# A change to a kernel

A Trainium2 kernel in raw Bass. Each change is traced through the code before it is run; then its result is given, and at the end why.

## The inputs

From the reference program:

~~~python
D_MODEL = 1024
BATCH = 1
SEQ = 256
DEPTH = 2
HEAD_DIM = 64
N_HEADS = D_MODEL // HEAD_DIM
D_FF = 4 * D_MODEL
DECAY_LORA = 64
AAA_LORA = 64
GATE_LORA = 160
N_SHIFT_MIX = 6
BLOCK_Q = 128
N_A_LAYERS = DEPTH // 2
N_B_LAYERS = DEPTH - N_A_LAYERS
NORM_EPS = 1e-6
GN_EPS = 64e-5
N_MIXERS = 2
NEG = -1e30
D_FF_2 = 4 * D_MODEL
RET_HEADS = 4
RET_DK = D_MODEL // RET_HEADS
RET_DV = 2 * RET_DK
RET_CHUNK = 128
RET_THETA = 10000.0
RET_IN = 2 * RET_HEADS * RET_DK + 2 * RET_HEADS * RET_DV
MOBA_HEADS = 8
MOBA_DH = D_MODEL // MOBA_HEADS
MOBA_BLOCK = 256
MOBA_TOPK = 3
MOBA_QCHUNK = 8
ROPE_THETA = 500000.0
ROPE_DIM = MOBA_DH // 4
MOBA_IN = 3 * MOBA_HEADS * MOBA_DH
_drawn_inputs = setup_inputs
def setup_inputs(seed=0):
    out = dict(first_inputs(seed))
    for name, value in second_inputs(seed + 1).items():
        if name != "x":
            out[name + "_2"] = value
    return out
def setup_inputs(seed=0):
    import zlib
    import numpy as np
    out = dict(_drawn_inputs(seed))
    spreads = {}
    factors = {'rwkv_w1': 8.0,
     'rwkv_w2': 8.0,
     'rwkv_a0': 2.977,
     'rwkv_a1': 3.052,
     'rwkv_a2': 3.171,
     'rwkv_k_k': 4.025,
     'rwkv_lnx_w': 2.787,
     'rwkv_lnx_b': 5.155,
     'kv_norm_g': 2.99,
     'k_norm_g': 5.84,
     'attn_norm_g': 5.918,
     'q_norm_g': 6.089,
     'ln_mlp_post_1_2': 2.787,
     'ln_mix_post_1_2': 2.904}
    for name, (base, spread) in spreads.items():
        noise = np.random.default_rng([zlib.crc32(name.encode()), seed]).standard_normal(out[name].shape)
        drawn = base * np.exp(spread * noise) if base else spread * noise
        out[name] = __import__('jax').numpy.asarray(drawn.astype(out[name].dtype))
    for name, factor in factors.items():
        out[name] = (out[name] * factor).astype(out[name].dtype)
    return out
~~~

## The kernel

This version passes the check below. Parts that the changes do not touch are left out, as marked.

~~~python
from contextlib import ExitStack
import numpy as np
import concourse.bass as bass
from concourse import mybir
F32 = mybir.dt.float32
F32R = mybir.dt.float32r
ACT = mybir.ActivationFunctionType
ALU = mybir.AluOpType
AXX = mybir.AxisListType.X
P = 128
D = 1024
T = 256
FF = 4096
MT = T // P
KT = D // P
RAW_RING, SPLIT_RING = 4, 2
UK, UN = 4, 512
NH = 16
HD = 64
# ... lines 20 to 25 left out
GEMMS = [("k", 8, 2), ("v", 8, 2), ("r", 8, 2), ("rwo", 8, 2), ("mlp0", 0, 0),
         ("fk", 8, 2), ("fq", 8, 2), ("fv", 8, 2), ("fo", 8, 2), ("mlp1", 0, 0),
         ("rq", 8, 2), ("rk", 8, 2), ("rv", 8, 4), ("rg", 8, 4), ("reo", 16, 2), ("mlp2", 0, 0),
         ("mq", 8, 2), ("mk", 8, 2), ("mv", 8, 2), ("mo", 8, 2), ("mlp3", 0, 0)]
READER = {"r": "act", "k": "act", "v": "act", "rwo": "sum", "fk": "act", "fv": "act", "fq": "act",
# ... lines 31 to 50 left out
U0, CHUNK0, READ_COUNT, UNITS = plan()
# ... lines 52 to 55 left out
TURNS = [("rwkv", "rwkv_norm_g", 8, True, 0), ("rwo", None, 8, False, 0), ("mlp0", "mlp_norm_g0", 8, True, 0),
         ("kv", "kv_norm_g", 8, True, 0), ("attn", "attn_norm_g", 8, False, 1), ("fo", None, 8, False, 0),
# ... lines 58 to 60 left out
TI = {t[0]: i for i, t in enumerate(TURNS)}
# ... lines 62 to 71 left out
TURNED0, SPLIT0, NORM0 = turn_counts()
RESIDUALS = {"rwkv": 0, "mlp0": 4, "kv": 8, "mlp1": 12, "ret": 16, "mlp2": 20, "moba": 24, "mlp3": 28}
ROOTS = {"rwkv": 0, "kv": 1, "ret": 2, "moba": 3}
FEEDS = ("rwo", "mlp0", "kv", "attn", "mlp1", "ret", "mlp2", "moba", "mlp3")
def turn_bank(name, b):
    return (6, 7, 4, 5)[b] if name in FEEDS else 4 + b % 4
def constants():
# ... lines 79 to 94 left out
    c["head_spread"] = (i[:, None] == (32 * (h // 2 % 4) + 2 * (h // 8) + h % 2)[None, :]).astype(f)
# ... lines 96 to 118 left out
def build(nc, a, out):
    with ExitStack() as ctx:
        def sb(name, shape, dt=F32):
            return ctx.enter_context(nc.sbuf_tensor(name, shape, dt))
        def sem(name):
            return ctx.enter_context(nc.semaphore(name))
        X = sb("X", [P, MT, D])
        raw = sb("raw", [P, RAW_RING, UK, UN])
        whi = sb("whi", [P, SPLIT_RING, UK, UN], F32R)
# ... lines 128 to 133 stand in the diff
        small = sb("small", [P, 128])
        att_nmax = sb("att_nmax", [P, 4, MT])
        att_sum = sb("att_sum", [P, NH, MT])
        ret_sums = sb("ret_sums", [P, RET_H * MT])
        NA = 24320
        arena = sb("arena", [P, NA])
        psum = [ctx.enter_context(nc.psum_tensor(f"bank{i}", [P, 512], F32)) for i in range(8)]
# ... lines 141 to 197 left out
        YQS = [raw[:, 2, 0], raw[:, 2, 0]] + [at(10496, UN)] * 2
        LNROW = raw[:, 3].rearrange("p (i k) n -> p i (k n)", i=2)
        ones, mids = at(24064, P), small[:, 104:120].unsqueeze(2)
        SPREAD = at(23040, KT, P)
        fK, fKP, fV, fQ = at(0, KT, T), at(8240, NH, T), at(12336, MT, D), at(14384, KT, T)
        fSQ, negc, frn = at(16432, KT, T), at(18480, T), at(18736, T)
# ... lines 204 to 210 stand in the diff
        rQ, rK = at(1536, RET_H, 2, T), at(7168, RET_H, 2, T)
        rV, rG = at(9216, MT, 2 * D), at(13312, MT, 2 * D)
        rA, rB = [at(17408 + 512 * i, 2, T) for i in range(2)], [at(18432 + 512 * i, 2, T) for i in range(2)]
        rPT = [at(o, 384) for o in (19456, 19840, 17408, 17792)]
        RET_BANK = [4, 6, 0, 2]
        POST = at(20224, 2, D)
# ... lines 217 to 229 left out
        lnrow_in, fox_in, ret_in, moba_in = sem("lnrow_in"), sem("fox_in"), sem("ret_in"), sem("moba_in")
        post_in, out_done = sem("post_in"), sem("out_done")
        ss_done, ms_done, sd_done, rstd_done, xn_ready = (sem(n) for n in (
            "ss_done", "ms_done", "sd_done", "rstd_done", "xn_ready"))
# ... lines 234 to 244 left out
        lw_ready, centred, exps_ready, sq_ready, sums_ready, sums_ms, sums_sd, rn_ready, rn_spread, spread_read = (
            sem(n) for n in ("lw_ready", "centred", "exps_ready", "sq_ready", "sums_ready", "sums_ms", "sums_sd",
                             "rn_ready", "rn_spread", "spread_read"))
# ... lines 248 to 264 left out
        wf_hi, wf_lo, f_prod, f_z, f_abs, f_ln, negc_ready, zeroed, bias_in = (sem(n) for n in (
            "wf_hi", "wf_lo", "f_prod", "f_z", "f_abs", "f_ln", "negc_ready", "zeroed", "bias_in"))
# ... lines 267 to 320 left out
        def _(act):
            done = [0]
            def hi_unit(u):
# ... lines 324 to 326 left out
                act.activation(whi[:, u % SPLIT_RING], raw[:, u % RAW_RING], ACT.Copy).then_inc(hi_done, 1)
            def hi_upto(n):
                while done[0] < min(n, UNITS):
                    hi_unit(done[0])
                    done[0] += 1
# ... lines 332 to 341 left out
            def root(name):
                act.wait_ge(ms_done, ROOTS[name] + 1)
                act.activation(norm_sd, norm_v, ACT.Sqrt).then_inc(sd_done, 1)
            def norm_first():
# ... lines 346 to 348 left out
                act.wait_ge(rstd_done, 1)
                for f in range(2):
                    s = slice(f * UN, (f + 1) * UN)
                    act.activation(XN[:, 1, s], X[:, 1, s], ACT.Copy, scale=norm_rstd[:, 1:2]).then_inc(xn_act, 1)
            def fetch(func):
                act.activation(small[:, 0:1], eps_col, func)
            def turn_hi(name, banks=None):
                i = TI[name]
                _, g, kt, _, half = TURNS[i]
                for b in banks or range(kt // 2):
                    act.wait_ge(turned, TURNED0[i] + b + 1)
                    if name == "attn":
                        act.wait_ge(turned_lo, SPLIT0[TI["kv"]] + b + 1)
# ... lines 362 to 384 left out
            def by_token(dst, func=ACT.Copy):
                return lambda n, j, b: act.activation(dst[:, j, n * UN:(n + 1) * UN], b[:, :], func,
                                                      scale=norm_rstd[:, j:j + 1])
            def mlp(i, after):
                b, name, t0 = U0[f"mlp{i}"], f"mlp{i}", 4 * MLP_STEPS * i
                def low_half(t):
# ... lines 391 to 396 left out
                    act.activation(UPL[:, t % 4], psum[up_bank(t)][:, T:2 * T], ACT.Copy).then_inc(up_low, 1)
                def hidden_hi(t):
                    act.wait_ge(square_done, t0 + t + 1)
                    act.activation(XH[:, KT + t % 8], HID[:, t % 4], ACT.Copy).then_inc(h_hi, 1)
# ... lines 401 to 422 left out
            def post_norm(i, u_of, bank0):
                for n in range(2):
# ... lines 425 to 427 left out
                    for m in range(MT):
# ... lines 429 to 436 left out
                        if n:
                            act.wait_ge(pms_done, 2 * i + m + 1)
                            act.activation(post_sd[:, m:m + 1], post_ms[:, m:m + 1], ACT.Sqrt, scale=1.0 / D,
                                           bias=norm_w[:, m:m + 1] if i % 2 else eps_col).then_inc(psd_done, 1)
            def head_squares(i, src):
                act.activation(KKSQ if i == 0 else fSQ, src, ACT.Square).then_inc(sq_ready, 1)
            def head_roots(i):
                act.wait_ge(sums_ms, i + 1)
                r = rn if i == 0 else frn
                act.activation(r, r, ACT.Sqrt).then_inc(sums_sd, 1)
            def attention(a0, heads, L, E, PT, name):
                for h in range(heads + 1):
                    if h < heads:
# ... lines 450 to 452 left out
                        for m in range(MT):
                            c0, c1 = (0, P) if m == 0 else (P, 3 * P)
                            ins = act.activation(E[:, h % 2, c0:c1], L[:, h % 2, c0:c1], ACT.Exp,
                                                 bias=att_nmax[:, h % 4, m:m + 1],
# ... lines 457 to 460 left out
                    if h >= 1:
# ... lines 462 to 465 left out
                        act.activation(PT[:, g % 2], psum[2 + g % 2][:, 0:384], ACT.Copy).then_inc(pt_ready, 1)
# ... lines 467 to 476 left out
            for b in range(4):
# ... lines 478 to 480 left out
                act.activation(XH[:, 2 * b:2 * b + 2], XM[0][:, 2 * b:2 * b + 2], ACT.Copy).then_inc(first_hi, 1)
            def mix_to_hi(order, half):
                act.wait_ge(mixed, order)
                act.activation(XH[:, half * KT:(half + 1) * KT], XM[order % 2], ACT.Copy).then_inc(mix_hi, 1)
# ... lines 485 to 503 left out
            for q, (dst, bias) in enumerate(((sT, "w0"), (aT, "a0"))):
                for b in range(4):
                    act.wait_ge(lora2, 4 * q + b + 1)
                    for j in range(2):
                        ins = act.activation(dst[:, 2 * b + j], bank_kt(4 + b)[:, j], ACT.Sigmoid,
                                             bias=gain(bias, 2 * b + j))
                    ins.then_inc(lora2_read, 1)
                if q == 0:
                    act.wait_ge(lora2_read, 4)
                    act.wait_ge(mix_lo, 2)
                    act.activation(lwT, sT, ACT.Copy, scale=-float(np.exp(-0.5))).then_inc(lw_ready, 1)
            head_roots(0)
            hi_upto(U0["r"] + 1)
            act.wait_ge(centred, 1)
            act.activation(E1, Lx, ACT.Exp).then_inc(exps_ready, 1)
            act.activation(E2, Lx, ACT.Exp, scale=-1.0).then_inc(exps_ready, 1)
            act.activation(state_scale, state_scale, ACT.Exp).then_inc(scale_ready, 1)
            read_chunk("v", 1, by_token_plain(V))
            hi_upto(U0["r"] + 3)
            act.wait_ge(spread_read, 4)
            for b in range(4):
                act.wait_ge(lora2, 8 + b + 1)
                act.activation(G[:, b // 2, (b % 2) * UN:(b % 2 + 1) * UN], psum[4 + b][:, :], ACT.Copy)\
# ... lines 527 to 529 left out
            hi_upto(U0["r"] + 4)
            def corner(c):
                for f in range(2):
                    act.wait_ge(first_masked, 2 * c + f + 1)
                    act.activation(MB[:, f], psum[4 + f][:, :].rearrange("p (h s) -> p h s", h=KT), ACT.Copy)\
                        .then_inc(beta_ready, 1)
                for f in range(2):
                    act.wait_ge(corner_prod, 2 * c + f + 1)
                    act.activation(X2[0:HD, f], psum[f][0:HD, :].rearrange("p (h s) -> p h s", h=KT), ACT.Copy)\
# ... lines 539 to 543 left out
            def norm_root(r):
                act.wait_ge(gn_ms, r + 1)
                act.activation(gn_var, gn_var, ACT.Sqrt).then_inc(gn_sd, 1)
# ... lines 547 to 549 left out
            for c in range(2):
# ... lines 551 to 554 left out
                for i in range(5):
                    for f in range(2):
                        act.wait_ge(half_prod, 10 * c + 2 * i + f + 1)
                        act.activation(PM[c][:, f], psum[4 + f][:, :].rearrange("p (h s) -> p h s", h=KT), ACT.Copy)\
# ... lines 559 to 561 left out
                    if c == 0 and i == 4:
                        hi_upto(U0["rwo"] + 2)
# ... lines 564 to 567 left out
                for f in range(2):
                    act.wait_ge(p1_prod, 2 * c + f + 1)
                    act.activation(X2[HD:P, f], psum[4 + f][HD:P, :].rearrange("p (h s) -> p h s", h=KT), ACT.Copy)\
                        .then_inc(p1_ready, 1)
                for f in range(2):
                    act.wait_ge(doubled, 10 * c + 8 + f + 1)
                    act.activation(PM[c][HD:P, f], TT_[HD:P, f], ACT.Copy).then_inc(t22_ready, 1)
                for f in range(2):
                    act.wait_ge(t12_prod, 2 * c + f + 1)
                    act.activation(PM[c][0:HD, f], psum[6 + f][0:HD, :].rearrange("p (h s) -> p h s", h=KT),
                                   ACT.Copy, scale=-1.0).then_inc(t12_ready, 1)
                if c == 0:
                    act.wait_ge(bonus_sum, 1)
                    act.activation(rn, psum[7][:, 0:T], ACT.Copy).then_inc(bonus_copied, 1)
                for g in range(4):
                    G_ = 4 * c + g
                    act.wait_ge(rhs_prod, G_ + 1)
                    act.activation(SR[g % 2], psum[4][:, 0:256], ACT.Copy, scale=-1.0).then_inc(rhs_ready, 1)
                    if c == 0 and g == 0:
                        act.wait_ge(bonus_turned, 1)
                        for q in range(2):
                            act.activation(
                                bonus[:, q * NH:(q + 1) * NH].rearrange("p (b j f) -> p j b f", b=2, j=4),
                                psum[7][:, T + q * P:T + (q + 1) * P].rearrange("p (j w) -> p j w", j=4)[:, :, 0:4]
                                .rearrange("p j (b f) -> p j b f", b=2), ACT.Copy).then_inc(bonus_read, 1)
                    if c == 0:
                        act.wait_ge(keys_turned, g + 1)
                        act.activation(KB, psum[6][:, :].rearrange("p (h s) -> p h s", h=4), ACT.Copy)\
# ... lines 596 to 599 left out
                    act.activation(SA[g % 2], psum[4][:, 256:512], ACT.Copy).then_inc(sa_ready, 1)
                    act.wait_ge(y_prod, G_ + 1)
                    act.activation(Y[:, c, g * 256:(g + 1) * 256], psum[5][:, 0:256], ACT.Copy).then_inc(y_ready, 1)
# ... lines 603 to 608 left out
            hi_upto(U0["rwo"] + 3)
            turn_hi("rwo", (2, 3))
            hi_upto(U0["rwo"] + 4 + 1)
            turn_hi("mlp0", (0, 1))
            hi_upto(U0["rwo"] + 4 + 2)
            turn_hi("mlp0", (2, 3))
            mlp(0, "kv")
            turn_hi("kv", (2, 3))
            hi_upto(U0["fk"] + 3)
            turn_hi("attn")
            read_chunk("fk", 0, by_feature(fK))
            hi_upto(U0["fk"] + 4)
            for q in range(4):
                square("kv", q)
            hi_upto(U0["fk"] + 5)
            fetch(ACT.Sqrt)
            root("kv")
            read_chunk("fk", 1, by_feature(fK))
# ... lines 627 to 651 stand in the diff
            hi_upto(U0["fo"] + 4 + 1)
            turn_hi("mlp1", (0, 1))
            hi_upto(U0["fo"] + 4 + 2)
            turn_hi("mlp1", (2, 3))
            fetch(ACT.Sqrt)
            mlp(1, "ret")
# ... lines 658 to 663 left out
            hi_upto(U0["rv"])
            act.wait_ge(rstd_done, NORM0[TI["ret"]] + 1)
# ... lines 666 to 669 left out
            def head_rms(h):
# ... lines 671 to 675 left out
                act.activation(ret_sums[:, 2 * h:2 * h + 2], ret_sums[:, 2 * h:2 * h + 2], ACT.Sqrt).then_inc(ret_sd, 1)
            fetch(ACT.Sqrt)
            hi_upto(U0["reo"] + 2)
# ... lines 679 to 683 left out
            hi_upto(U0["reo"] + 3)
# ... lines 685 to 687 left out
            hi_upto(U0["mlp2"] + 2)
            turn_hi("mlp2", (2, 3))
            mlp(2, None)
            act.wait_ge(rstd_done, NORM0[TI["mlp2"]] + 1)
            post_norm(1, lambda n: U0["mlp2"] + MLP_UNITS - 1 + n, 2)
            turn_hi("moba", (0, 1))
            hi_upto(U0["mq"] + 2)
# ... lines 695 to 697 left out
            hi_upto(U0["mq"] + 3)
            root("moba")
            hi_upto(U0["mv"] + 2)
            act.wait_ge(rstd_done, NORM0[TI["moba"]] + 1)
            read_chunk("mv", 0, by_token(mV))
            fetch(ACT.Exp)
            read_chunk("mv", 1, by_token(mV))
            attention(NH, MOBA_H, mL, mE, mPT, "mo")
# ... lines 706 to 708 left out
            hi_upto(U0["mlp3"] + 2)
            turn_hi("mlp3", (2, 3))
            mlp(3, None)
            act.wait_ge(rstd_done, NORM0[TI["mlp3"]] + 1)
            post_norm(3, lambda n: U0["mlp3"] + MLP_UNITS - 1 + n, 2)
        @block.vector
        def _(dve):
            done = [0]
            steps = [0]
            def step(ins):
                steps[0] += 1
                ins.then_inc(dve_step, 1)
                dve.wait_ge(dve_step, steps[0])
            def lo_unit(u):
                dve.wait_ge(hi_done, u + 1)
                dve.tensor_tensor(wlo[:, u % SPLIT_RING], raw[:, u % RAW_RING],
                                  whi[:, u % SPLIT_RING].bitcast(F32), ALU.subtract).then_inc(lo_done, 1)
            def lo_upto(n):
                while done[0] < min(n, UNITS):
                    lo_unit(done[0])
                    done[0] += 1
            def stats(name):
                n = NORM0[TI[name]]
                dve.wait_ge(ss_done, 4 * (n + 1))
                step(dve.tensor_tensor(norm_ms, norm_ss[:, :, 0], norm_ss[:, :, 1], ALU.add))
                last = dve.tensor_scalar(norm_v, norm_ms, 1.0 / D, NORM_EPS, ALU.mult, ALU.add)
# ... lines 735 to 737 left out
                else:
                    step(last)
# ... lines 740 to 743 left out
                else:
                    if name == "kv":
# ... lines 746 to 748 left out
                last.then_inc(rstd_done, 1)
                dve.wait_ge(rstd_done, n + 1)
# ... lines 751 to 755 left out
            def turn_lo(name, banks=None):
                i = TI[name]
                _, g, kt, _, half = TURNS[i]
                for b in banks or range(kt // 2):
# ... lines 760 to 762 left out
                    if g is None:
                        dve.tensor_tensor(XL[:, k:k + 2], src, XH[:, k:k + 2].bitcast(F32), ALU.subtract)\
                            .then_inc(turned_lo, 1)
                        continue
                    for j in range(2):
                        ins = dve.scalar_tensor_tensor(XL[:, k + j], src[:, j], gain(g, 2 * b + j),
                                                       XH[:, k + j].bitcast(F32), ALU.mult, ALU.subtract)
                    ins.then_inc(turned_lo, 1)
            def residual_chunks(name, after):
                for n in range(2):
# ... lines 773 to 778 left out
                    for m in range(MT):
                        x = X[:, m, n * UN:(n + 1) * UN]
                        dve.tensor_tensor(x, x, psum[(g % 2) * 2 + m][:, :], ALU.add).then_inc(residual, 1)
            def mlp(i, after):
# ... lines 783 to 810 left out
                if after:
                    for n in range(2):
# ... lines 813 to 816 left out
                        for m in range(MT):
                            x = X[:, m, n * UN:(n + 1) * UN]
                            dve.scalar_tensor_tensor(x, psum[2 + 2 * n + m][:, :], norm_w[:, m:m + 1], x,
                                                     ALU.mult, ALU.add).then_inc(residual, 1)
# ... lines 821 to 845 left out
            def head_means(i, scale, eps):
                r, bank = (rn, 0) if i == 0 else (frn, 4)
                dve.wait_ge(sums_ready, i + 1)
                dve.tensor_scalar(r, psum[bank][:, 0:T], scale, eps, ALU.mult, ALU.add).then_inc(sums_ms, 1)
# ... lines 850 to 855 left out
            def head_sums(i, scale, eps):
                head_means(i, scale, eps)
                head_inverses(i)
# ... lines 859 to 871 left out
            def attention(a0, heads, scale, L, CAUSAL, dh, O, name):
                per = 512 // (MT * dh)
                for h in range(heads + 4):
                    if h < heads:
# ... lines 876 to 878 left out
                        dve.scalar_tensor_tensor(L[:, h % 2], psum[h % 2][:, 0:384], scale, CAUSAL,
                                                 ALU.mult, ALU.add).then_inc(masked, 1)
# ... lines 881 to 905 left out
            def mix_to_lo(j, order, half):
                dve.wait_ge(mix_hi, j)
                s = slice(half * KT, (half + 1) * KT)
                dve.tensor_tensor(XL[:, s], XM[order % 2], XH[:, s].bitcast(F32), ALU.subtract).then_inc(mix_lo, 1)
            def first_to_lo(b):
                dve.wait_ge(first_hi, b + 1)
                s = slice(2 * b, 2 * b + 2)
                dve.tensor_tensor(XL[:, s], XM[0][:, s], XH[:, s].bitcast(F32), ALU.subtract).then_inc(first_lo, 1)
# ... lines 914 to 958 left out
            dve.tensor_tensor(Lx, Lx, mids.broadcast_to((P, 2 * KT, LW)), ALU.subtract).then_inc(centred, 1)
# ... lines 960 to 962 left out
            for b in range(4):
                dve.wait_ge(rn_spread, b + 1)
                dve.tensor_tensor(kkT[:, b:KT:4], KKR[:, b:KT:4], bank_kt(4 + b), ALU.mult).then_inc(spread_read, 1)
            lo_upto(10)
            dve.wait_ge(spread_read, 4)
# ... lines 968 to 978 left out
            dve.scalar_tensor_tensor(kT, sqT, 1.0, kT, ALU.add, ALU.mult).then_inc(prepared, 1)
# ... lines 980 to 988 left out
            def prepare(c):
# ... lines 990 to 992 left out
                for f in range(2):
                    dve.wait_ge(turn_prod, 2 * c + f + 1)
                    step(dve.tensor_tensor(TI_[:, f], bank8(6 + f), eight(0), ALU.mult))
                    dve.tensor_tensor(TI_[:, f], TI_[:, f], eight(1), ALU.add).then_inc(ti_ready, 1)
# ... lines 997 to 999 left out
            def level(c, i, work):
                for f in range(2):
# ... lines 1002 to 1004 left out
                    dve.tensor_tensor(TI_[rows, f], TI_[rows, f], bank8(6 + f)[rows], ALU.subtract).then_inc(inv_doubled, 1)
# ... lines 1006 to 1008 left out
                    else:
                        dve.wait_ge(step_prod, 2 * c + f + 1)
                        dve.tensor_tensor(TT_[:, f], TT_[:, f], bank8(f), ALU.subtract).then_inc(doubled, 1)
# ... lines 1012 to 1030 left out
            def group_norm(r, part):
                y2 = Y[:, r // 2, (r % 2) * UN:(r % 2 + 1) * UN]
                y = y2.rearrange("p (h d) -> p h d", h=8)
                if part == 0:
                    dve.wait_ge(y_ready, 2 * r + 2)
                    step(dve.tensor_reduce(gn_mean, y, AXX, ALU.add))
                    step(dve.tensor_scalar(gn_mean, gn_mean, 1.0 / HD, None, ALU.mult))
                elif part == 1:
                    dve.tensor_tensor(y, y, gn_mean.unsqueeze(2).broadcast_to((P, 8, HD)), ALU.subtract)\
                        .then_inc(y_centred, 1)
                elif part == 2:
                    dve.wait_ge(y_squared, r + 1)
                    step(dve.tensor_reduce(gn_var, YQS[r].rearrange("p (h d) -> p h d", h=8), AXX, ALU.add))
                    dve.tensor_scalar(gn_var, gn_var, 1.0 / HD, GN_EPS, ALU.mult, ALU.add).then_inc(gn_ms, 1)
                elif part == 3:
                    dve.wait_ge(gn_sd, r + 1)
                    step(dve.reciprocal(gn_var, gn_var))
                    step(dve.tensor_tensor(y, y, gn_var.unsqueeze(2).broadcast_to((P, 8, HD)), ALU.mult))
                elif part == 4:
                    dve.wait_ge(gate_ready, r + 1)
                    step(dve.tensor_tensor(y2, y2, G[:, r // 2, (r % 2) * UN:(r % 2 + 1) * UN], ALU.mult))
                else:
                    v = W[:, (r % 2) * UN:(r % 2 + 1) * UN] if r >= 2 else V[:, 0, r * UN:(r + 1) * UN]
                    dve.tensor_tensor(y2, y2, v, ALU.add)\
# ... lines 1055 to 1107 left out
            residual_chunks("rwo", "mlp0")
            lo_upto(U0["mlp0"] + 2)
            turn_lo("mlp0", (2, 3))
            mlp(0, "kv")
            lo_upto(U0["fk"] + 3)
            turn_lo("attn")
# ... lines 1114 to 1123 stand in the diff
                for j in range(2):
                    p = b + 4 * j
                    for f in range(2):
                        s = slice(f * HD, (f + 1) * HD)
# ... lines 1128 to 1144 stand in the diff
                    p = b + 4 * j
                    for f in (1, 0):
                        s = slice(f * HD, (f + 1) * HD)
# ... lines 1148 to 1158 stand in the diff
            lo_upto(U0["mlp1"] + 2)
            turn_lo("mlp1", (2, 3))
            mlp(1, "ret")
            stats("ret")
            lo_upto(U0["rq"] + 3)
            dve.wait_ge(ret_in, 16 * 3)
            dve.wait_ge(row_ready, 1)
            dve.tensor_tensor(rCOS, psum[6][:, 0:T], rCOS, ALU.mult)
            step(dve.tensor_tensor(rSIN, psum[6][:, 0:T], rSIN, ALU.mult))
            cos2 = rCOS.unsqueeze(1).broadcast_to((P, 2, T))
            sin2 = rSIN.unsqueeze(1).broadcast_to((P, 2, T))
            for i, (name, dst) in enumerate((("rq", rQ), ("rk", rK))):
                for n in range(2):
# ... lines 1172 to 1175 left out
                    for j in range(2):
# ... lines 1177 to 1182 left out
                        dve.tensor_tensor(dst[:, h, 0], rA[s][:, 0], rB[s][:, 1], ALU.subtract)
                        dve.tensor_tensor(dst[:, h, 1], rB[s][:, 0], rA[s][:, 1], ALU.add).then_inc(rotated, 1)
# ... lines 1185 to 1194 left out
            def head_norm(h):
                dve.wait_ge(ret_ss, 2 * h + 2)
                s = ret_sums[:, 2 * h:2 * h + 2]
                dve.tensor_scalar(s, s, 1.0 / RET_DV, NORM_EPS, ALU.mult, ALU.add).then_inc(ret_ms, 1)
                dve.wait_ge(ret_sd, h + 1)
                step(dve.reciprocal(s, s))
# ... lines 1201 to 1231 left out
            step(dve.tensor_copy(mRB, psum[6][:, 0:T]))
# ... lines 1233 to 1241 left out
            def rope(i, name, src, b):
# ... lines 1243 to 1246 left out
                step(dve.tensor_tensor(mTMP[0:ROPE], bank_kt(4 + b)[0:ROPE],
                                       mSIN[0:ROPE].unsqueeze(1).broadcast_to((ROPE, 2, T)), ALU.mult))
                step(dve.tensor_tensor(mTMP2[0:ROPE], x, mCOS[0:ROPE].unsqueeze(1).broadcast_to((ROPE, 2, T)),
                                       ALU.mult))
                dve.tensor_tensor(x, mTMP[0:ROPE], mTMP2[0:ROPE], ALU.add).then_inc(roped, 1)
# ... lines 1252 to 1262 left out
            attention(NH, MOBA_H, MOBA_D ** -0.5, mL, mCAUSAL, MOBA_D, mO, "mo")
# ... lines 1264 to 1270 left out
        def _(pool):
            pool.wait_ge(const_in, 16 * (len(CONST_KEEP) - 2))
            pool.wait_ge(sums_ready, 1)
            pool.dma_start(SPREAD0.rearrange("p k f -> p (k f)"), a["head_spread"]).then_inc(spread_in, 16)
# ... lines 1275 to 1286 left out
            def gate(r):
# ... lines 1288 to 1290 left out
                bs = bonus[:, c * NH + (r % 2) * 8:c * NH + (r % 2) * 8 + 8]
# ... lines 1292 to 1299 left out
                pool.tensor_tensor(w, w, LNROW[:, 1, cols], ALU.add).then_inc(pool_step, 1)
# ... lines 1301 to 1316 left out
            level_masks(1)
            for r in range(1, 4):
                gate(r)
            pool.wait_ge(h_lo, 4 * MLP_STEPS)
            pool.dma_start(wf.rearrange("p k n -> p (k n)"), a["wf"]).then_inc(fox_in, 16)
            pool.dma_start(fbias[0:NH, :], a["f_bias"]).then_inc(fox_in, 16)
# ... lines 1323 to 1335 stand in the diff
                pool.dma_start(dst, a[n]).then_inc(ret_in, 16)
            for i in range(2):
                pool.dma_start(POST[:, i], a[ROWS[2 + i]].partition_broadcast(P)).then_inc(post_in, 16)
            pool.wait_ge(h_lo, 12 * MLP_STEPS)
            for n, dst, k in (("rope_cos", mCOS, ROPE), ("rope_sin", mSIN, ROPE), ("rope_swap", mSWAP, P),
                              ("causal", mCAUSAL, P)):
# ... lines 1342 to 1346 left out
        def _(pe):
            def turn(name, src, banks=None):
                i = TI[name]
# ... lines 1350 to 1388 left out
            def chunk(name, n, form, half=0, kts=KT, ready=None, mid=None, by_rows=False):
                g = CHUNK0[name] + n
                if g >= 2 and READ_COUNT[g - 2][0] != "sum":
                    who, c = READ_COUNT[g - 2]
                    pe.wait_ge(acc_read[who], c)
                for kg in range(kts // UK):
                    u = U0[name] + n * (kts // UK) + kg
                    pe.wait_ge(lo_done, u + 1)
                    s = u % SPLIT_RING
                    for k in range(UK):
                        kt = kg * UK + k
                        if ready is not None and n == 0 and kt % 2 == 0:
                            ready(kt // 2)
                        if mid is not None and kt == mid[0]:
                            mid[1]()
                        if by_rows and kg == kts // UK - 1:
                            break
                        first, last = kt == 0, kt == kts - 1
                        x = half * KT + kt
                        if form == "token":
                            for m in range(MT):
                                ins = passes(psum[(g % 2) * 2 + m][:, :], (XH, XL), (whi, wlo),
                                             (slice(None), x, slice(m * P, (m + 1) * P)),
                                             (slice(None), s, k), first, last)
                        else:
                            for f in range(UK):
                                o = psum[(g % 2) * 2 + f // 2][:, (f % 2) * T:(f % 2 + 1) * T]
                                ins = passes(o, (whi, wlo), (XH, XL),
                                             (slice(None), s, k, slice(f * P, (f + 1) * P)),
                                             (slice(None), x), first and f % 2 == 0, last and f % 2 == 1)
                    if by_rows and kg == kts // UK - 1:
                        for m in range(MT):
                            for k in range(UK):
                                x = half * KT + kg * UK + k
                                ins = passes(psum[(g % 2) * 2 + m][:, :], (XH, XL), (whi, wlo),
                                             (slice(None), x, slice(m * P, (m + 1) * P)),
                                             (slice(None), s, k), False, k == UK - 1)
                            if m == 0:
                                ins.then_inc(half_done, 1)
                    ins.then_inc(unit_used, 1)
            def split_ready(name, fed=True):
                def ready(b):
                    if b == 1 and not fed:
                        feed(name, 1)
                    pe.wait_ge(turned_lo, SPLIT0[TI[name]] + b + 1)
                return ready
            def mlp(i, after):
                b, name, t0 = U0[f"mlp{i}"], f"mlp{i}", 4 * MLP_STEPS * i
                def up(u, j, kg):
                    pe.wait_ge(lo_done, u + 1)
                    for f in range(UK):
# ... lines 1440 to 1445 left out
                        for k2 in range(0, UK, 2):
                            kt = kg * UK + k2
                            if t == 0:
                                pe.wait_ge(turned_lo, SPLIT0[TI[name]] + kt // 2 + 1)
                            cols = slice(f * P, (f + 1) * P)
                            for e in range(2):
                                pe.matmul(bank[:, :], whi[:, u % SPLIT_RING, k2 + e, cols],
                                          XHL[:, kt + e].rearrange("p h t -> p (h t)"), start=(kt + e == 0), stop=False)
# ... lines 1454 to 1484 left out
            def head_sums(i, sq):
                pe.wait_ge(sq_ready, i + 1)
                for p in range(KT):
                    q, j = p // 4, p % 4
                    ins = pe.matmul(psum[4 if i else 0][32 * j:32 * j + 32, 0:T], keep["head_window"][:, 14 - 2 * q:46 - 2 * q],
                                    sq[:, p], start=(q == 0), stop=(q == 1 and i == 0))
                if i:
                    pe.wait_ge(rstd_done, NORM0[TI["kv"]] + 1)
                    for m in range(MT):
                        ins = pe.matmul(psum[4][:, m * P:(m + 1) * P], norm_w[:, m:m + 1].broadcast_to((P, P)),
                                        ident[:, :], start=False, stop=(m == 1))
                ins.then_inc(sums_ready, 1)
            def head_spread(i, r):
                pe.wait_ge(rn_ready, i + 1)
                pe.wait_ge(spread_in, 16 if i == 0 else 32)
                for p in range(KT):
                    q, j = p // 4, p % 4
                    rows = slice(32 * j, 32 * j + 32)
                    ins = pe.matmul(psum[4 + j][:, q * T:(q + 1) * T], (SPREAD if i else SPREAD0)[rows, p], r[rows],
                                    start=(q == 0), stop=(q == 1))
                    if q:
                        ins.then_inc(rn_spread, 1)
# ... lines 1507 to 1546 left out
            def att_ready(a0, name, O):
                def ready(b):
# ... lines 1549 to 1551 left out
                    pe.wait_ge(turned_lo, SPLIT0[TI[name]] + b + 1)
# ... lines 1553 to 1569 left out
            chunk("k", 0, "feature", 0, ready=lambda b: pe.wait_ge(first_lo, b + 1))
# ... lines 1571 to 1574 left out
            chunk("v", 0, "token", 1, ready=lambda b: pe.wait_ge(mix_lo, 1))
# ... lines 1576 to 1597 left out
            def gates():
                pe.wait_ge(spread_read, 4)
# ... lines 1600 to 1607 left out
            chunk("r", 0, "feature", 0, ready=lambda b: pe.wait_ge(mix_lo, 2), mid=(4, gates))
# ... lines 1609 to 1824 left out
                            feed("mlp0", 0)
                        for m in range(MT):
                            ins = passes(psum[(g % 2) * 2 + m][:, :], (XH, XL), (whi, wlo),
                                         (slice(None), kt, slice(m * P, (m + 1) * P)), (slice(None), u % SPLIT_RING, k),
                                         kt == 0, kt == KT - 1)
                    ins.then_inc(unit_used, 1)
            mlp(0, "kv")
# ... lines 1832 to 1851 stand in the diff
            pe.wait_ge(bias_in, 16 * 4)
            attention(0, NH, HD, lambda h: fQ2[h % 2][:, h // 2], lambda h: fKP[:, h], fE, fPT, fV, "fo", fO)
            chunk("fo", 0, "token", ready=att_ready(0, "fo", fO))
            chunk("fo", 1, "token", mid=(6, lambda: feed("mlp1", 0)))
            mlp(1, "ret")
            def ret_row():
                pe.wait_ge(rstd_done, NORM0[TI["ret"]] + 1)
                spread_row(norm_rstd, 6, 0, P).then_inc(row_ready, 1)
            chunk("rq", 0, "feature", ready=split_ready("ret", False), mid=(6, ret_row))
            chunk("rq", 1, "feature")
            for n in range(2):
                chunk("rk", n, "feature")
            for n in range(4):
                chunk("rv", n, "token")
            for n in range(3):
                chunk("rg", n, "token")
# ... lines 1868 to 1887 left out
            chunk("rg", 3, "token")
# ... lines 1889 to 1892 left out
            def reo_ready(b):
# ... lines 1894 to 1896 left out
                pe.wait_ge(turned_lo, SPLIT0[TI["reo"]] + b + 1)
            chunk("reo", 0, "token", kts=2 * KT, ready=reo_ready)
            chunk("reo", 1, "token", kts=2 * KT, by_rows=True)
# ... lines 1900 to 1912 left out
            chunk("mq", 0, "feature", ready=split_ready("moba"))
            def moba_row():
                pe.wait_ge(rstd_done, NORM0[TI["moba"]] + 1)
                spread_row(norm_rstd, 6, 0, P).then_inc(row_ready, 1)
            chunk("mq", 1, "feature", mid=(2, moba_row))
            chunk("mk", 0, "feature")
            rope_swap(0, "mq", mQ)
            chunk("mk", 1, "feature")
            chunk("mv", 0, "token")
            rope_swap(1, "mk", mK)
            chunk("mv", 1, "token")
            pe.wait_ge(acc_read["act"], READ_COUNT[CHUNK0["mv"]][1])
            pe.wait_ge(roped, 8)
            attention(NH, MOBA_H, MOBA_D, lambda h: mQ[:, h], lambda h: mK[:, h], mE, mPT, mV, "mo", mO)
            chunk("mo", 0, "token", ready=att_ready(NH, "mo", mO))
            chunk("mo", 1, "token", by_rows=True)
# ... lines 1929 to 1942 left out
def laid_out(i):
# ... lines 1944 to 1959 left out
    o["wf"] = by_partition(np.concatenate([f["kv_w"][:, 2 * D::2], f["kv_w"][:, 2 * D + 1::2]], 1))
    o["f_bias"] = np.concatenate([f["kv_f_bias"].reshape(-1)[::2], f["kv_f_bias"].reshape(-1)[1::2]]).reshape(NH, 1)
    cols = np.arange(D).reshape(RET_H, P, 2).transpose(0, 2, 1).reshape(-1)
    ret, mo = f["w_in_0_2"], f["w_in_1_2"]
    w = {"r": f["rwkv_w_rkv"][0, 0], "k": f["rwkv_w_rkv"][0, 1], "v": f["rwkv_w_rkv"][0, 2],
         "rwo": f["rwkv_w_o"][0], "fk": f["kv_w"][:, :D], "fv": f["kv_w"][:, D:2 * D],
         "fq": f["attn_w_q"][0], "fo": f["attn_w_o"][0],
# ... lines 1967 to 1985 left out
~~~

## The check

Each version is built for the chip and then run in the instruction-level simulator with its race detector on. The run must end, and the outputs must be finite and agree with the reference within bounds. A version can fail by a data race, a semaphore race, a deadlock, NaN or inf, wrong values, a read of memory that it has not written, or a refusal by the build. The simulator fills memory that was never written with NaN and refuses most reads of bytes that still belong to an earlier tile.

## Change 1, to the kernel above

~~~diff
--- before.py
+++ after.py
@@ -128,6 +128,7 @@
         wlo = sb("wlo", [P, SPLIT_RING, UK, UN], F32R)
         XHL = sb("XHL", [P, 2 * KT, 2, T], F32R)
         XH, XL = XHL[:, :, 0], XHL[:, :, 1]
+        WFH, WFL = (sb(n, [P, KT * NH], F32R)[:, :] for n in ("wf_high", "wf_low"))
         vecs = sb("vecs", [P, len(VECS), KT])
         keep = {n: sb(f"c_{n}", list(a[n].shape)) for n in CONST_KEEP if n != "causal"}
         ident = keep["ident"]
@@ -204,7 +205,6 @@
         fQ2 = [fQ, fSQ]
         wf, fz, fl = at(18992, KT, NH), at(19120, T), at(19376, T)
         fc, fbias = at(19632, T), at(7600, 1)
-        WFH, WFL = (XHL[:, KT, i, 0:KT * NH] for i in range(2))
         fL, fE, fPT = at(19888, 2, 384), at(20656, 2, 384), at(21424, 2, 384)
         fO, fCAUSAL = at(22192, MT, D), at(7200, 384)
         rDEC, rCOS, rSIN = at(0, RET_H, T), at(1024, T), at(1280, T)
@@ -627,25 +627,27 @@
             hi_upto(U0["fq"] + 2)
             act.wait_ge(acc_read["act"], READ_COUNT[CHUNK0["fk"] + 1][1])
             head_squares(1, fK)
+            act.wait_ge(fox_in, 16 * 3)
+            act.activation(WFH, wf.rearrange("p k n -> p (k n)"), ACT.Copy).then_inc(wf_hi, 1)
             read_chunk("fq", 0, by_feature(fQ))
             hi_upto(U0["fq"] + 4)
             head_roots(1)
+            act.wait_ge(f_abs, 1)
+            act.activation(fl[0:NH, :], fl[0:NH, :], ACT.Exp, scale=-1.0).then_inc(f_abs, 1)
+            act.wait_ge(f_abs, 2)
+            act.activation(fl[0:NH, :], fl[0:NH, :], ACT.Ln, bias=1.0).then_inc(f_ln, 1)
+            fetch(ACT.Sqrt)
             read_chunk("fq", 1, by_feature(fQ))
             act.wait_ge(acc_read["act"], READ_COUNT[CHUNK0["fq"] + 1][1])
             hi_upto(U0["fv"] + 2)
             act.wait_ge(sums_ready, 2)
             head_squares(2, fQ)
-            act.wait_ge(fox_in, 16 * 3)
-            act.activation(WFH, wf.rearrange("p k n -> p (k n)"), ACT.Copy).then_inc(wf_hi, 1)
+            hi_upto(U0["fv"] + 3)
+            head_roots(2)
+            fetch(ACT.Exp)
             act.wait_ge(rstd_done, NORM0[TI["kv"]] + 1)
             read_chunk("fv", 0, by_token(fV))
             hi_upto(U0["fv"] + 4)
-            head_roots(2)
-            act.wait_ge(f_abs, 1)
-            act.activation(fl[0:NH, :], fl[0:NH, :], ACT.Exp, scale=-1.0).then_inc(f_abs, 1)
-            act.wait_ge(f_abs, 2)
-            act.activation(fl[0:NH, :], fl[0:NH, :], ACT.Ln, bias=1.0).then_inc(f_ln, 1)
-            fetch(ACT.Exp)
             read_chunk("fv", 1, by_token(fV))
             attention(0, NH, fL, fE, fPT, "fo")
             turn_hi("fo")
@@ -1114,10 +1116,24 @@
             lo_upto(U0["fk"] + 5)
             stats("kv")
             lo_upto(U0["fq"] + 4)
+            dve.wait_ge(wf_hi, 1)
+            dve.tensor_tensor(WFL, wf.rearrange("p k n -> p (k n)"), WFH.bitcast(F32), ALU.subtract).then_inc(wf_lo, 1)
+            dve.wait_ge(f_prod, 1)
+            dve.wait_ge(fox_in, 16 * 3)
+            step(dve.tensor_copy(fc[0:NH, :], psum[5][0:NH, T:2 * T]))
+            step(dve.tensor_tensor(fz[0:NH, :], psum[5][0:NH, 0:T], fc[0:NH, :], ALU.add))
+            step(dve.tensor_tensor(fz[0:NH, :], psum[6][0:NH, 0:T], fz[0:NH, :], ALU.mult))
+            dve.tensor_scalar(fz[0:NH, :], fz[0:NH, :], fbias[0:NH, :], None, ALU.add).then_inc(f_z, 1)
+            dve.wait_ge(f_z, 1)
+            dve.scalar_tensor_tensor(fl[0:NH, :], fz[0:NH, :], -1.0, fz[0:NH, :], ALU.mult, ALU.max)\
+                .then_inc(f_abs, 1)
             head_sums(1, 1.0 / HD, 0.0)
             lo_upto(U0["fv"] + 2)
-            dve.wait_ge(wf_hi, 1)
-            dve.tensor_tensor(WFL, wf.rearrange("p k n -> p (k n)"), WFH.bitcast(F32), ALU.subtract).then_inc(wf_lo, 1)
+            dve.wait_ge(f_ln, 1)
+            step(dve.scalar_tensor_tensor(fz[0:NH, :], fz[0:NH, :], 0.0, fl[0:NH, :], ALU.min, ALU.subtract))
+            step(dve.memset(fl, 1.0))
+            step(dve.tensor_tensor_scan(fc[0:NH, :], fl[0:NH, :], fz[0:NH, :], 0.0, ALU.mult, ALU.add))
+            dve.tensor_scalar(negc[0:NH, :], fc[0:NH, :], -8.0, None, ALU.mult).then_inc(negc_ready, 1)
             dve.wait_ge(zeroed, 1)
             for b in range(4):
                 dve.wait_ge(rn_spread, 4 + b + 1)
@@ -1128,17 +1144,8 @@
                         ins = dve.scalar_tensor_tensor(fKP[s, 2 * p + f], bank_kt(4 + b)[s, j],
                                                        gain("k_norm_g", p)[s], fK[s, p], ALU.mult, ALU.mult)
                 ins.then_inc(spread_read, 1)
-            lo_upto(U0["fv"] + 4)
             head_sums(2, 1.0 / HD, 0.0)
-            dve.wait_ge(f_prod, 1)
-            dve.wait_ge(fox_in, 16 * 3)
-            step(dve.tensor_copy(fc[0:NH, :], psum[5][0:NH, T:2 * T]))
-            step(dve.tensor_tensor(fz[0:NH, :], psum[5][0:NH, 0:T], fc[0:NH, :], ALU.add))
-            step(dve.tensor_tensor(fz[0:NH, :], psum[6][0:NH, 0:T], fz[0:NH, :], ALU.mult))
-            dve.tensor_scalar(fz[0:NH, :], fz[0:NH, :], fbias[0:NH, :], None, ALU.add).then_inc(f_z, 1)
-            dve.wait_ge(f_z, 1)
-            dve.scalar_tensor_tensor(fl[0:NH, :], fz[0:NH, :], -1.0, fz[0:NH, :], ALU.mult, ALU.max)\
-                .then_inc(f_abs, 1)
+            lo_upto(U0["fv"] + 3)
             for b in range(4):
                 dve.wait_ge(rn_spread, 8 + b + 1)
                 for j in range(2):
@@ -1148,11 +1155,8 @@
                         ins = dve.scalar_tensor_tensor(fQ2[f][s, p], bank_kt(4 + b)[s, j],
                                                        gain("q_norm_g", p)[s], fQ[s, p], ALU.mult, ALU.mult)
                 ins.then_inc(spread_read, 1)
-            dve.wait_ge(f_ln, 1)
-            step(dve.scalar_tensor_tensor(fz[0:NH, :], fz[0:NH, :], 0.0, fl[0:NH, :], ALU.min, ALU.subtract))
-            step(dve.memset(fl, 1.0))
-            step(dve.tensor_tensor_scan(fc[0:NH, :], fl[0:NH, :], fz[0:NH, :], 0.0, ALU.mult, ALU.add))
-            dve.tensor_scalar(negc[0:NH, :], fc[0:NH, :], -8.0, None, ALU.mult).then_inc(negc_ready, 1)
+                if b == 0:
+                    lo_upto(U0["fv"] + 4)
             lo_upto(U0["fo"] + 1)
             attention(0, NH, 1.0 / 8, fL, fCAUSAL, HD, fO, "fo")
             residual_chunks("fo", "mlp1")
@@ -1323,13 +1327,14 @@
             pool.dma_start(fCAUSAL, a["causal"]).then_inc(fox_in, 16)
             pool.dma_start(SPREAD.rearrange("p k f -> p (k f)"), a["head_spread"]).then_inc(spread_in, 16)
             pool.memset(fKP, 0.0).then_inc(zeroed, 1)
+            pool.wait_ge(zeroed, 1)
+            pool.wait_ge(negc_ready, 1)
+            for f in range(2):
+                pool.dma_start(fKP[HD * (1 - f):HD * (1 - f) + 1, f:NH:2, :], negc[8 * f:8 * f + 8, :])\
+                    .then_inc(bias_in, 16)
             pool.wait_ge(spread_read, 12)
             for f in range(2):
                 pool.dma_start(fQ2[f][HD * (1 - f):HD * (1 - f) + 1].rearrange("p k t -> p (k t)"), a["ones_row"])\
-                    .then_inc(bias_in, 16)
-            pool.wait_ge(negc_ready, 1)
-            for f in range(2):
-                pool.dma_start(fKP[HD * (1 - f):HD * (1 - f) + 1, f:NH:2, :], negc[8 * f:8 * f + 8, :])\
                     .then_inc(bias_in, 16)
             pool.wait_ge(h_lo, 8 * MLP_STEPS)
             for n, dst in (("ret_decay", at(0, RET_H * T)), ("ret_cos", rCOS), ("ret_sin", rSIN)):
@@ -1832,20 +1837,23 @@
             chunk("fk", 0, "feature", ready=split_ready("kv", False))
             chunk("fk", 1, "feature")
             chunk("fq", 0, "feature", 1, ready=lambda b: pe.wait_ge(turned_lo, SPLIT0[TI["fo"]]))
-            head_sums(1, fSQ)
-            chunk("fq", 1, "feature", 1)
-            head_spread(1, frn)
-            chunk("fv", 0, "token")
-            pe.wait_ge(spread_read, 8)
-            head_sums(2, fSQ)
             pe.wait_ge(fox_in, 16 * 3)
             pe.wait_ge(wf_lo, 1)
             for k in range(KT):
                 cols = slice(k * NH, (k + 1) * NH)
                 pe.matmul(psum[5][0:NH, :], WFH[:, cols], XHL[:, k].rearrange("p h t -> p (h t)"), start=(k == 0), stop=False)
                 pe.matmul(psum[5][0:NH, 0:T], WFL[:, cols], XH[:, k], start=False, stop=(k == KT - 1))
+            pe.wait_ge(rstd_done, NORM0[TI["kv"]] + 1)
             spread_row(norm_rstd, 6, 0, NH).then_inc(f_prod, 1)
+            head_sums(1, fSQ)
+            chunk("fq", 1, "feature", 1)
             pe.wait_ge(f_z, 1)
+            head_spread(1, frn)
+            def query_sums():
+                pe.wait_ge(spread_read, 5)
+                head_sums(2, fSQ)
+            chunk("fv", 0, "token", mid=(4, query_sums))
+            pe.wait_ge(spread_read, 8)
             head_spread(2, frn)
             chunk("fv", 1, "token")
             pe.wait_ge(spread_read, 12)
~~~

### Trace

1. Hunks in order.
 - Allocation: WFH and WFL leave `XHL[:, KT, i]` for two tensors of [128, 128] F32R, 512 B per partition each.
 - ACT: the `wf_hi` copy moves before the fq chunk-0 read. The Exp/Ln pair (`f_abs`, `f_ln`) follows `head_roots(1)`. `head_roots(2)` precedes the fv chunk-0 read, after `hi_upto(U0["fv"] + 3)`.
 - DVE: `wf_lo`, `f_z`, `f_abs` move before `head_sums(1)`. The scan and `negc_ready` move before the key loop. `lo_upto` calls are split to fv+3 and fv+4.
 - Pool: the negc DMAs into fKP go before the ones_row DMAs, behind a new `zeroed` wait.
 - PE: forget-gate matmuls (banks 5, 6) follow fq chunk 0. `head_sums(2)` (bank 4) runs inside fv chunk 0 behind `spread_read` 5.

2. Operands and space. `WFH[:, cols]` is a [128, 16] F32R stationary and the moving operand is 512 wide, into `psum[5][0:NH, :]`: one bank, legal. Both names have 128 columns, matching `wf.rearrange("p k n -> p (k n)")`. WFH is written by ACT before DVE's `wf_hi` wait. WFL is written by DVE before PE's `wf_lo` wait. Growth is 1 KiB per partition; the total cannot be formed because the sizes of `vecs` and `keep` are left out.

3. Do banks 5 and 6 still hold turns when the gate matmuls start? The attn turns use banks 6, 7, 4, 5. PE has already passed `pe.wait_ge(turned_lo, SPLIT0[TI["fo"]])` at the start of fq chunk 0, and each DVE low half follows its ACT high half. The gate's moving operand is `XHL[:, k]`, k 0 to 7: the kv half, which fv still uses later, so it is intact. `spread_row` reads `norm_rstd`, now behind `rstd_done` at NORM0[kv]+1. The row comes earlier than before.

4. First stretch, looking for a cycle. ACT waits `fox_in` 48. Pool queues wf, fbias and fCAUSAL before its memset and its new waits, so 48 arrives. ACT raises `wf_hi`, then reads fq chunk 0. DVE has made unit fq in `lo_upto(U0["fk"] + 5)`, and in `lo_upto(U0["fq"] + 4)` first feeds fq+1. PE finishes chunk 0, which frees the two split slots for fq+2 and fq+3; ACT converts fq+2 before its read and fq+3 after it. DVE finishes fq+3, passes `wf_hi` and raises `wf_lo`. PE, stopped at `wf_lo` with chunk 0 finished, proceeds. Nothing DVE needed lay behind PE's wait.

5. Next stretch. PE raises `f_prod`, then `head_sums(1)` passes on `sq_ready` 2 and raises `sums_ready` 2. DVE makes fc, fz, `f_z` 1 and `f_abs` 1, then `sums_ms` 2. ACT, at `head_roots(1)`, gives `sums_sd`, then sees `f_abs` 1, writes 2 by Exp and raises `f_ln`. DVE inverts frn without needing `f_ln`; its inverses need only ACT's root, issued before the `f_abs` wait. Each increment has one possible meaning, so no semaphore ambiguity either.

6. Does `head_spread(1)` overwrite banks 5 and 6 while DVE reads the gate? PE has `pe.wait_ge(f_z, 1)` just before it, and `f_z` is on the last instruction after both `psum[5]` reads and the `psum[6]` read, each stepped. Bank 4's reader is `head_means`, ordered through `rn_ready` 2.

7. Middle stretch. DVE `lo_upto(U0["fv"] + 2)` needs ACT's hi units fv and fv+1, issued before and after the fq chunk-1 read; PE fq chunk 1 needs lo_done fq+4 and ACT's read of fk chunk 1, both already given. ACT squares fQ into fSQ after `sums_ready` 2, so PE's earlier read of fSQ has ended. ACT then attempts unit fv+2, whose slot was held by fv. PE uses fv at kg=0, before `mid` at kt 4, so the slot frees. No cycle.

8. `query_sums` waits for 5 where 8 used to stand. Is 5 enough? Four increments come from the rwkv loop; the fifth ends b=0 of the key loop, which reads `bank_kt(4 + b)`, bank 4 alone. `head_sums(2)` writes only `psum[4]`; banks 5 to 7 stay with DVE. The open fv accumulation is in banks 0 and 1, so by the Trainium skill's PSUM page, where `first_mm` clears only its own bank and quadrants, neither group damages the other. `spread_read` 8 then stands before `head_spread(2)`.

9. DVE reaches `head_sums(2)` only after all four key trips, having seen `rn_spread` 8: PE has finished reading frn, so rewriting it is ordered. ACT's `head_roots(2)` meets `sums_ms` 3, since PE's sums precede the rest of chunk fv 0. That chunk's kg=1 needs lo_done fv+2, given long before.

10. Last units. DVE `lo_upto(U0["fv"] + 3)` uses the unit ACT made before `head_roots(2)`. At query trip b=0 `rn_spread` 9 comes from PE after fv chunk 0. DVE then wants hi fv+3; ACT makes it after reading fv chunk 0, whose matmuls are complete and whose slot fv+1 is free. PE chunk fv 1 gets lo_done fv+3 and fv+4. It closes.

11. Pool and the fKP rows. The memset is waited through `zeroed` before the DMA writes. f=0 writes partition 64 of even heads, f=1 partition 0 of odd heads; DVE writes partitions 0–63 of even and 64–127 of odd heads. The bytes are disjoint. Could Pool block on `negc_ready`? DVE reaches it with only `f_ln` and earlier work, none from Pool. The only printed `bias_in` wait is 64, all four DMAs together, so reordering cannot mislead it. Ones_row keeps its `spread_read` 12.

12. Memory moved earlier: fz, fl, fc occupy 19120–19888 and negc 18480–18736, clear of fSQ (ends 18480), frn, wf and fL. They are written after `stats("kv")`, as before. The scan reads fl after its stepped memset and fz after its step; `f_ln` covers ACT's use of fl. Definitions of some mlp0 and kv scratch are left out.

13. Weighing: no printed line leaves a cycle, an unordered bank or changed arithmetic. The riskiest new access is `head_sums(2)` into bank 4 during the key loop, closed by `pe.wait_ge(spread_read, 5)` with the fifth increment on bank 4's last read. The remaining doubt is the unseen space total and helpers. The forecast is a pass.

Verdict before the run: it passes the check (chance of passing: 88 in 100).

### Result

The version passed the check.

## Why change 1 passed

A near version failed with a data race:

~~~text
RaceCondition: Single-core race (core 0)
WRITE(arena) without proper synchronization with prior op WRITE(arena) which is Pool instruction #48, but this WRITE is only synchronized with Pool instructions through #43. The current op is SDMA packets on SWDGE queue 0 (qPoolDynamic) engines 0,1,2,3,4,5,6,7,8,9,10,11,12,13,14,15 (#7 on engine 0).
Prior Instruction I-5077 :  PL Memset out=[dt.float32@arena_set+8240:[[24320, 128], [1, 4096]]] mode=Const constant=0  update:S[zeroed]++1
[cut]
~~~

From that version to this one:

~~~diff
--- before.py
+++ after.py
@@ -1328,4 +1328,5 @@
             pool.dma_start(SPREAD.rearrange("p k f -> p (k f)"), a["head_spread"]).then_inc(spread_in, 16)
             pool.memset(fKP, 0.0).then_inc(zeroed, 1)
+            pool.wait_ge(zeroed, 1)
             pool.wait_ge(negc_ready, 1)
             for f in range(2):
~~~

The weak place is the moved bias DMA into `fKP`, queued by Pool right after `pool.memset(fKP, 0.0).then_inc(zeroed, 1)`. `pool.wait_ge(negc_ready, 1)` does not cover the memset: DVE raises `negc_ready` before its own `dve.wait_ge(zeroed, 1)`. Queue order does not cover it either. The Trainium skill's GPSIMD page says completion of a Pool instruction gates only what waits on its semaphore. So `pool.wait_ge(zeroed, 1)` is the only line ordering the memset before the rows of `negc`.

The near version lacks exactly that line. The message names WRITE(arena) by SWDGE packets against the prior `PL Memset` at arena+8240, which is `fKP = at(8240, NH, T)`, 16 × 256 = 4096 elements. The packets were synchronised with Pool only through #43, not #48. That they belong to the first `negc` DMA is likely; the cut message does not show the operands.

Before the change those DMAs stood behind `pool.wait_ge(spread_read, 12)`. Counts five to eight come from DVE after its `zeroed` wait, so the memset was covered.

The deciding rule, that a DMA must be synchronised with the write it overwrites, directly or through another engine that waited for it, comes from the message and the version before the change, and agrees with that page.

On a chip. No chip run of this version is shown, and a pass in the simulator leaves that open.

The trace in hindsight. The forecast was right. Step 11 decided it: "The memset is waited through `zeroed` before the DMA writes." It did not say that `negc_ready` alone fails to imply `zeroed`, and step 13 ranked the bank 4 sums as riskiest, while the near run broke at the memset.

One statement in step 11 is false: that DVE reaches `negc_ready` with "none from Pool". DVE first passes `dve.wait_ge(fox_in, 16 * 3)`, fed by three DMAs that Pool queues. They are queued before the memset, so no cycle follows.

Step 6's order through `rn_ready` rests on the left-out `head_inverses`. The result settles, for the simulator, the space total and helpers that step 13 left open.

To carry over. When a Pool DMA is moved earlier, past a wait that also covered a Pool memset of the same bytes, check that a remaining wait implies that memset's completion. Trace whether the remaining semaphore is raised before or after its producer saw the memset.
